# A change to a kernel

A Trainium2 kernel in raw Bass. Each change is traced through the code before it is run; then its result is given, and at the end why.

## The inputs

From the reference program:

~~~python
D_MODEL = 2048
BATCH = 1
SEQ = 512
DEPTH = 1
N_MIXERS = 3
HEAD_DIM = 64
N_HEADS = D_MODEL // HEAD_DIM
BRANCH = N_HEADS * HEAD_DIM
N_KV_A = N_HEADS // 8
KV_A = N_KV_A * HEAD_DIM
WINDOW = 128
BLOCK = 128
NORM_EPS = 1e-6
NEG = -1e30
A_COLS = BRANCH + 2 * KV_A + BRANCH
B_COLS = 4 * BRANCH
C_COLS = 4 * BRANCH + N_HEADS
DEPTH_2 = 2
MEM_TOKENS = 256
EPS = 1e-6
ROPE_THETA = 10000.0
Q_BLOCK = 128
MLA_HEADS = D_MODEL // 256
QK_NOPE_DIM = 128
QK_ROPE_DIM = 64
QK_HEAD_DIM = QK_NOPE_DIM + QK_ROPE_DIM
V_HEAD_DIM = 128
Q_LORA_RANK = D_MODEL // 4
KV_LORA_RANK = D_MODEL // 8
MLA_WIDTH = MLA_HEADS * V_HEAD_DIM
CONV_WIDTH = D_MODEL // 4
CONV_K = 3
MEM_HEADS = 4
MEM_HEAD_DIM = D_MODEL // 16
MEM_WIDTH = MEM_HEADS * MEM_HEAD_DIM
MIX_WIDTH = MLA_WIDTH + CONV_WIDTH + MEM_WIDTH
IN_SPLITS = (Q_LORA_RANK, KV_LORA_RANK, QK_ROPE_DIM, CONV_WIDTH, CONV_WIDTH, CONV_WIDTH, MEM_WIDTH, MIX_WIDTH)
_drawn_inputs = setup_inputs
def setup_inputs(seed=0):
    out = dict(first_inputs(seed))
    for name, value in second_inputs(seed + 1).items():
        if name != "x":
            out[name + "_2"] = value
    return out
def setup_inputs(seed=0):
    import zlib
    import numpy as np
    out = dict(_drawn_inputs(seed))
    spreads = {}
    factors = {'q_norm_g_2': 8.0, 'kv_norm_g_2': 8.0, 'mem_norm_g_2': 8.0, 'post_norm_g_2': 3.068}
    for name, (base, spread) in spreads.items():
        noise = np.random.default_rng([zlib.crc32(name.encode()), seed]).standard_normal(out[name].shape)
        drawn = base * np.exp(spread * noise) if base else spread * noise
        out[name] = __import__('jax').numpy.asarray(drawn.astype(out[name].dtype))
    for name, factor in factors.items():
        out[name] = (out[name] * factor).astype(out[name].dtype)
    return out
~~~

## The kernel

This version passes the check below. Parts that the changes do not touch are left out, as marked.

~~~python
# ... lines 1 to 4 stand in the diff
    from concourse import mybir
    F32, F32R, I32 = mybir.dt.float32, mybir.dt.float32r, mybir.dt.int32
    ACT = mybir.ActivationFunctionType
    ALU = mybir.AluOpType
    AX = mybir.AxisListType
    P = 128
    D, S, MEM = 2048, 512, 256
    KT, TB, MB = D // P, S // P, MEM // P
    EPS = 1e-6
    CW = KT * P
# ... lines 15 to 18 left out
    LAYERS, MLA, MH, CT = 2, 8, 4, 4
    WO, MEMORY, QL, KVL, KPE, CONV, QM, HEAD = 0, 16, 25, 29, 31, 32, 44, 48
    N2 = HEAD + 3 * MLA
    KEYS, VALUES, MVT = (1, 3, 5, 7), (8, 0, 2, 4, 6), (4, 3, 3, 3, 3)
    MEMS = (5, 4)
    MW = [MVT[VALUES.index(n)] * 512 if n in VALUES else CW for n in range(len(KEYS + VALUES))]
# ... lines 25 to 43 left out
    def chunk2(l, p, i=0, stride=0):
        slot = p % 2
        memory = p // N2 + (p % N2 >= QL)
        n = l * N2 + (N1 + p) + i * stride
        uses = l * (N2 // 2) + (N1 // 2 + p // 2) + i * (stride // 2)
        accs = l * (N2 // 2 - MEMS[slot]) + (N1 // 2 + p // 2 - memory * MEMS[slot]) + i * (stride // 2)
        return Chunk(n, slot, uses, accs, 2)
# ... lines 51 to 53 left out
    X_PARTS = (slice(0, 2), slice(2, 4), slice(4, 8), slice(8, 12), slice(12, 16))
    FIRST = (slice(0, 512), slice(512, 1024), slice(1024, 2048))
    POSTN, PREN, QN, KVN = 2, 3, 4, 5
    def norm_no(l, which):
        return l * 4 + which
# ... lines 59 to 65 stand in the diff
    EARLY = 5
    SPLIT_AT = (0, 1, 3, 4, 6, 7, 9, 10)
    def sq_no(l, which):
        return l * SQ_LAYER + (0, KT, 2 * KT, 2 * KT + QRT, SQ_LAYER)[which - 2]
    def loads_of(l, w):
        slot = w % XR
        return slot, l * len(range(slot, ODD, XR)) + (w // XR + 1)
    residual = nc.dram_tensor("residual", (LAYERS + 1, P, KT * S), F32, kind="Internal").ap()\
        .rearrange("l p c -> p l c")
    ctx = ExitStack()
    with ctx:
        free = [(nc.sbuf_base + 63) // 64 * 64]
        def sb(name, cols, dt=F32, at=None):
            if at is None:
                at = free[0]
                free[0] += (cols * 4 + 63) // 64 * 64
            return nc.alloc_sbuf_tensor_at(name, [P, cols], dt, offset=at)
        raw = [sb(f"raw{s}", CW) for s in range(2)]
        hi = [sb(f"hi{s}", CW, F32R) for s in range(2)]
        lo = [sb(f"lo{s}", CW, F32R) for s in range(2)]
        h_hi, h_lo = sb("h_hi", KT * S, F32R), sb("h_lo", KT * S, F32R)
        g = sb("g", KT * S)
        m0 = free[0]
        m_hi, m_lo = sb("m_hi", KT * MEM, F32R), sb("m_lo", KT * MEM, F32R)
        m1 = m0 + 4 * KT * MEM
        a0 = free[0]
        area = sb("area", 4096)
        cst = sb("cst", C_COLS)
        gn = sb("gn", GL + LAYERS * GN)
        snk = sb("snk", 2 * PAIRS)
        cs = sb("cs", S)
        zt = sb("zt", S, at=free[0])
        kr_hi = sb("kr_hi", S, F32R)
        r_mem = sb("r_mem", MEM)
# ... lines 100 to 106 stand in the diff
        angle, posi = sb("angle", 3 * S, at=m0), sb("posi", S, I32, at=m0 + 12288)
# ... lines 108 to 114 stand in the diff
        k_hi, k_lo = sb("k_hi", 640, F32R, at=a0), sb("k_lo", 640, F32R, at=a0 + 2560)
        vcur, q1 = sb("vcur", 512, at=a0 + 5120), sb("q1", 2 * S, F32R, at=a0 + 7168)
        k_lo_all = sb("k_lo_all", 2 * S, F32R, at=a0 + 11264)
        htmp, xr = sb("htmp", HT * S, at=a0), sb("xr", 2 * XR * S, at=a0)
        u = sb("u", S + 2, at=a0 + 4096)
        qacc, rxx = sb("qacc", S, at=a0 + 4096), sb("rxx", S, at=a0 + 2048)
        qm, ptm = sb("qm", 2 * S, at=a0), sb("ptm", MB * S, at=a0 + 4096)
        mv, mk = sb("mv", MB * 512, at=a0 + 8192), sb("mk", MH * MEM, at=a0 + 12288)
        qn_hi, kn_hi, v = sb("qn_hi", S, F32R, at=a0), sb("kn_hi", S, F32R, at=a0 + 2048), sb("v", TB * 256, at=a0 + 4096)
        prob2 = sb("prob2", TB * S, at=a0 + 8192)
        tz, sg = sq[:, 0:S], sq[:, S:2 * S]
        cv, cg = sq[:, 0:S], sq[:, S:2 * S]
        ident, ones = cst[:, IDENT:IDENT + P], cst[:, ONES:ONES + P]
# ... lines 128 to 133 stand in the diff
        sc = ctx.enter_context(nc.psum_tensor("sc", [P, 2048], F32))
        def bank(b, n=512, off=0):
# ... lines 136 to 141 stand in the diff
            return ctx.enter_context(nc.semaphore(name))
        loaded = [sem("loaded0"), sem("loaded1")]
        consts_in, pos_in, gains_in, window_in = (sem(f"{n}_in") for n in ("consts", "pos", "gains", "window"))
        x_in = [sem(f"x_in{c}") for c in range(len(X_PARTS))]
        first_in, hi_first, lo_first = [sem("first_in0"), sem("first_in1")], sem("hi_first"), sem("lo_first")
        memrows_in, memory_in, residual_in = sem("memrows_in"), sem("memory_in"), [sem(f"residual_in{n}") for n in range(XR)]
        x_last_in = [sem(f"x_last_in{c}") for c in range(4)]
        x_stored, stored, out_stored = sem("x_stored"), sem("residual_stored"), sem("out_stored")
        waited = sem("waited")
        hi_done, lo_done, chunk_done = sem("hi_done"), sem("lo_done"), sem("chunk_done")
        evacuated = [sem("evacuated0"), sem("evacuated1")]
        squared, added, sums_done, ms_done, rs_done = (
            sem(n) for n in ("squared", "added", "sums_done", "ms_done", "rs_done"))
        x_squared, x_added = sem("x_squared"), sem("x_added")
        diag_done, r_done, norm_link, half_set = (sem(n) for n in ("diag_done", "r_done", "norm_link", "half_set"))
        h_hi_done, h_even, h_odd, h_done = (sem(n) for n in ("h_hi_done", "h_even", "h_odd", "h_done"))
# ... lines 158 to 164 stand in the diff
        scores1, soft1_link, shift1, exp1, probs1 = (
            sem(n) for n in ("scores1", "soft1_link", "shift1", "exp1", "probs1"))
        turned1, pt1_act, pt1_dve, values1, tanh1, y1 = (
            sem(n) for n in ("turned1", "pt1_act", "pt1_dve", "values1", "tanh1", "y1"))
        lat_normed, lat_hi_done, lat_done = sem("lat_normed"), sem("lat_hi_done"), sem("lat_done")
        kr_link, kr_hi_done, conv_link, u_pad = (sem(n) for n in ("kr_link", "kr_hi_done", "conv_link", "u_pad"))
        scores_m, soft_m_link, shift_m, exp_m, probs_m, turned_m, ptm_done, values_m, om_done = (
            sem(n) for n in ("scores_m", "soft_m_link", "shift_m", "exp_m", "probs_m", "turned_m", "ptm_done", "values_m", "om_done"))
        qk_hi_done, rot_link, qr_hi_done, qk_done, v_done = (sem(n) for n in ("qk_hi_done", "rot_link", "qr_hi_done", "qk_done", "v_done"))
        scores2, soft2_link, shift2, exp2, probs2 = (sem(n) for n in ("scores2", "soft2_link", "shift2", "exp2", "probs2"))
        turned2, pt2_act, pt2_dve, values2, tanh2, gate_b, y_a, y_b = (
            sem(n) for n in ("turned2", "pt2_act", "pt2_dve", "values2", "tanh2", "gate_b", "y_a", "y_b"))
# ... lines 177 to 179 left out
        def _(sp):
            sp.dma_start(gn[:, :], gains).then_inc(gains_in, 16)
            def load(c, src, width=CW):
                if c.back is not None:
                    sp.wait_ge(lo_done, c.n + (1 - c.back))
                sp.dma_start(raw[c.slot][:, 0:width], src).then_inc(loaded[c.slot], 16)
            def load_x(c):
                part = slice(X_PARTS[c].start * S, X_PARTS[c].stop * S)
                sp.dma_start(g[:, part], xT[:, part]).then_inc(x_in[c], 16)
            def load_first(n):
                sp.dma_start(raw[0][:, FIRST[n]], w1[:, 0, FIRST[n]]).then_inc((first_in + loaded[0:1])[n], 16)
# ... lines 191 to 199 left out
            sp.dma_start(posi[:, :], pos.partition_broadcast(P)).then_inc(pos_in, 16)
            sp.dma_start(cst[:, :], consts).then_inc(consts_in, 16)
            load(chunk1(2), w1[:, 2, :])
            sp.dma_start(snk[:, :], sinks.partition_broadcast(P)).then_inc(window_in, 16)
            sp.dma_start(win[:, :], window).then_inc(window_in, 16)
            sp.dma_start(memrow0[:, :], mem[:, 0, :]).then_inc(memrows_in, 16)
            sp.dma_start(memrow1[:, :], mem[:, 1, :]).then_inc(memrows_in, 16)
            load(chunk1(3), w1[:, 3, :])
# ... lines 208 to 214 stand in the diff
                with sp.Fori(0, MEMORY // 2) as i:
                    for p in range(2):
                        load2(p, i, 2)
                for n, width in enumerate(MW):
                    load2(MEMORY + n, width=width)
# ... lines 220 to 223 left out
                with sp.Fori(0, MLA // 2) as i:
                    for j in range(6):
                        load2(HEAD + j, i, 6, HW[j // 3] if j % 3 == 0 else CW)
            for p in range(2):
                load(chunk2(LAYERS, p), w2[:, LAYERS * N2 + p, :])
# ... lines 229 to 234 stand in the diff
                pool.sem_inc(waited, 1)
            def add_square(to, no, slot):
                pool.wait_ge(squared, no + 1)
                pool.wait_ge(added, no + 2)
                pool.tensor_tensor(to[:, :], to[:, :], sq[:, tile(slot)], ALU.add).then_inc(added, 1)
            def add_first_squares(to, no):
                pool.wait_ge(squared, no + 2)
                pool.tensor_tensor(to[:, :], sq[:, 0:S], sq[:, S:2 * S], ALU.add).then_inc(added, 2)
            def add_squares(to, no, tiles):
                add_first_squares(to, no)
                with pool.Fori(1, tiles // 2) as i:
                    add_square(to, i * 2 + no, 0)
                    add_square(to, i * 2 + no + 1, 1)
            def root(no, n=TB):
                pool.wait_ge(ms_done, no + 1)
                pool.tensor_tensor(r[:, 0:n], ms[:, 0:n], half[:, 0:n], ALU.pow).then_inc(rs_done, 1)
            pool.sem_inc(added, 2)
            pool.memset(half, -0.5).then_inc(half_set, 1)
            pool.wait_ge(half_set, 1)
            pool.wait_ge(x_added, ODD + 1)
# ... lines 255 to 263 left out
            with pool.Fori(0, KVH // 2) as n:
                for j in range(2):
                    with pool.Fori(0, PAIRS // KVH) as m:
# ... lines 267 to 276 left out
                        pool.wait_ge(v_in, 1)
                        pool.wait_ge(values1, i + 1)
                        settle()
                        for half_ in HALVES:
# ... lines 281 to 291 stand in the diff
                add_squares(sqacc, sq_no(l, POSTN), KT)
                root(norm_no(l, POSTN))
                root(norm_no(l, PREN))
                add_squares(qacc, sq_no(l, QN), QRT)
# ... lines 296 to 305 stand in the diff
                pe.wait_ge(lo_done, c.n + 1)
                if c.back is not None:
                    pe.wait_ge(evacuated[c.slot], c.accs)
            def passes(to, w_hi, w_lo, x_hi, x_lo, first, last, w_moves=False):
                for n, (a, b) in enumerate(((w_hi, x_hi), (w_hi, x_lo), (w_lo, x_hi))):
                    a, b = (b, a) if w_moves else (a, b)
                    ins = pe.matmul(to, a, b, start=first and n == 0, stop=last and n == 2)
                return ins
# ... lines 314 to 316 left out
            def features_low_last(c, x_hi, x_lo):
                pe.wait_ge(hi_done, c.n + 1)
                if c.back is not None:
                    pe.wait_ge(evacuated[c.slot], c.accs)
                w_hi, w_lo, to = hi[c.slot], lo[c.slot], acc[c.slot][:, :]
# ... lines 322 to 324 left out
                pe.wait_ge(lo_done, c.n + 1)
# ... lines 326 to 378 left out
            def sums(count_on, squares, of=sqacc):
                pe.wait_ge(count_on, squares)
                for b in range(TB):
                    ins = pe.matmul(ov[0][:, b:b + 1], of[:, tile(b, P)], ones[:, 0:1], start=True, stop=True)
                ins.then_inc(sums_done, 1)
            def spread(no, to, n=S, diag=dg):
                pe.wait_ge(diag_done, no + 1)
                pe.matmul(to, ones, diag[:, 0:n], start=True, stop=True).then_inc(r_done, 1)
# ... lines 387 to 394 left out
            def scores_first(i):
                pe.wait_ge(q_split, i + 1)
                pe.wait_ge(kcur_done, i * 3 + 3)
                for b in range(TB):
                    for par in range(2):
                        to = bank(2 * par + b // 2, 256, b % 2 * 256)
# ... lines 401 to 450 left out
            def features_behind_y(l, p, before, last_values):
                c, d, lag = chunk2(l, p), chunk2(l, p + 1), KT // 2
                begin(c)
                for k in range(KT):
                    if k == 4:
                        last_values()
                    pe.wait_ge(y_done, before + (k + 1))
                    ins = k_tile(c, k, h_hi, h_lo, k == 0, k == KT - 1)
                    if k == KT - 1:
                        ins.then_inc(chunk_done, 1)
                    if k == lag:
                        pe.wait_ge(hi_done, d.n + 1)
                        pe.wait_ge(evacuated[d.slot], d.accs)
                    if k >= lag:
                        high(d, k - lag, k == lag)
                for k in range(KT - lag, KT):
                    high(d, k, False)
                pe.wait_ge(lo_done, d.n + 1)
                for k in range(KT):
                    ins = low(d, k, k == KT - 1)
                ins.then_inc(chunk_done, 1)
            def out_product(l):
                with pe.Fori(1, KT // 2) as i:
# ... lines 474 to 480 stand in the diff
                    pe.wait_ge(lo_done, ch.n + 1)
                    for k in range(KT):
                        if k == pause and meanwhile is not None:
                            meanwhile()
                        w, x = tile(k, P), tile(k, MEM)
                        ins = passes(to, hi[ch.slot][:, w], lo[ch.slot][:, w], m_hi[:, x], m_lo[:, x], k == 0, k == KT - 1)
                    ins.then_inc(chunk_done, 1)
                def memory_values(c):
                    ch = chunk2(l, MEMORY + VALUES[c])
                    first, last = VALUES[c] == min(VALUES), VALUES[c] == max(VALUES)
                    pe.wait_ge(lo_done, ch.n + 1)
# ... lines 492 to 497 left out
                    ins.then_inc(chunk_done, 1)
                pe.wait_ge(m_done, l * ODD + ODD)
# ... lines 500 to 591 left out
                def values_head(no, j):
                    turned_read(no)
                    pe.wait_ge(y_a, no)
                    for k in range(TB):
                        ins = pe.matmul(ov[0][:, :], v[:, (2 * k + j) * P:(2 * k + j + 1) * P], prob2[:, tile(k)], start=k == 0, stop=k == TB - 1)
                    ins.then_inc(values2, 1)
                def head(i, j, first=False, last=False):
                    no = l * MLA + (i * 2 + (j + 1))
                    hc = chunk2(l, HEAD + 3 * j, i, 6)
                    def end_of_memory():
                        pe.wait_ge(ptm_done, l * MH + MH)
                        values_mem(MH - 1)
                        project_pair(hc).then_inc(chunk_done, 1)
# ... lines 605 to 608 left out
                    if not first:
                        ins.then_inc(chunk_done, 1)
# ... lines 611 to 614 left out
                    features(chunk2(l, HEAD + 3 * j + 2, i, 6), h_hi, h_lo, meanwhile=[(12, lambda: turn_head(no))], last_reader=last)
                head(0, 0, True)
                pe.wait_ge(om_done, l * MH + (MH + 1))
                head(0, 1)
                with pe.Fori(1, MLA // 2 - 1) as i:
                    head(i, 0)
# ... lines 621 to 630 stand in the diff
                act.wait_ge(loaded[c.slot], (c.uses + 1) * 16)
                if c.back is not None:
                    act.wait_ge(chunk_done, c.n + (1 - c.back))
                act.activation(hi[c.slot][:, 0:width], raw[c.slot][:, 0:width], ACT.Copy).then_inc(hi_done, 1)
            def multiplied(c):
                act.wait_ge(chunk_done, c.n + 1)
            def square(src, no, slot):
                act.wait_ge(added, no + 1)
                act.activation(sq[:, tile(slot)], src, ACT.Square).then_inc(squared, 1)
            def y_hi_tile(t):
                act.activation(h_hi[:, tile(t)], g[:, tile(t)], ACT.Copy).then_inc(y_hi_done, 1)
            act.wait_ge(gains_in, 16)
            act.activation(r_rows[:, 0:1], gn[:, 0:1], ACT.Copy)
            def split_first(n):
                act.wait_ge((first_in + loaded[0:1])[n], 16)
                act.activation(hi[0][:, FIRST[n]], raw[0][:, FIRST[n]], ACT.Copy).then_inc(hi_first if n < 2 else hi_done, 1)
# ... lines 647 to 751 left out
            act.wait_ge(chunk_done, N1)
            y_hi_tiles(chunk2(0, WO + 1), lambda: act.wait_ge(y1, PAIRS + 1))
            def reload_residual(l, w):
                slot = w % XR
                act.dma_start(xr[:, tile(slot, 2 * S)], residual[:, col(l), tile(w, 2 * S)]).then_inc(residual_in[slot], 16)
            def output_tile(l, t, slot, c, nxt, width=CW):
                if nxt is not None:
                    split(nxt, width)
                multiplied(c)
                square(acc[c.slot][:, :], t + sq_no(l, POSTN), slot)
                act.activation(g[:, tile(t)], acc[c.slot][:, :], ACT.Copy).then_inc(evacuated[c.slot], 1)
# ... lines 763 to 784 stand in the diff
                    reload_residual(l, w)
                split(chunk2(l, MEMORY + 2), MW[2])
                for t in range(KT):
                    if t in SPLIT_AT[:6]:
                        n = 3 + SPLIT_AT.index(t)
# ... lines 790 to 792 left out
                    act.wait_ge(x_new, l * KT + (t + 1))
                    act.activation(h_hi[:, tile(t)], g[:, tile(t)], ACT.Copy, scale=gn[:, col(l * GN + (GL + PRE + t))])\
                        .then_inc(h_hi_done, 1)
                    if t % 2 == 1:
                        w = t // 2
                        act.dma_start(residual[:, col(l + 1), tile(w, 2 * S)], g[:, tile(w, 2 * S)]).then_inc(stored, 16)
# ... lines 799 to 873 left out
                def head(i, j, first=False, last=False):
# ... lines 875 to 906 left out
                    for b in range(2):
                        act.activation(prob2[:, :].rearrange("p (k q) -> p k q", k=TB)[:, :, tile(b, P)],
                                       bank(b).rearrange("p (k q) -> p k q", k=TB), ACT.Copy).then_inc(pt2_act, 1)
                    act.wait_ge(evacuated[gb.slot], gb.accs + 1)
                    act.activation(tz, dg[:, :], ACT.Tanh, scale=0.5).then_inc(tanh2, 1)
# ... lines 912 to 915 left out
                    head(i, 1)
                head(MLA // 2 - 1, 0)
                head(MLA // 2 - 1, 1, last=True)
                act.wait_ge(y_b, l * MLA + MLA)
# ... lines 920 to 935 stand in the diff
                dve.wait_ge(hi_done, c.n + 1)
                dve.tensor_tensor(lo[c.slot][:, 0:width], raw[c.slot][:, 0:width], hi[c.slot][:, 0:width].bitcast(F32),
                                  ALU.subtract).then_inc(lo_done, 1)
            class Links:
                def __init__(self, sem_, start):
                    self.sem, self.start, self.n = sem_, start, 0
                def then(self, ins):
                    self.n += 1
                    ins.then_inc(self.sem, 1)
                    dve.wait_ge(self.sem, self.start + self.n)
            def newton(no, link, n=TB):
                dve.wait_ge(rs_done, no + 1)
# ... lines 948 to 959 left out
            def token_norm(no, link, count, features_):
                dve.wait_ge(sums_done, count)
                norm(no, link, features_, ov[0][:, 0:TB])
# ... lines 963 to 969 left out
            def norm_links(l, which):
                return Links(norm_link, l * 21 + (8, 12, 17, 23, 29)[which - 2])
# ... lines 972 to 976 left out
            def split_first(n):
# ... lines 978 to 981 left out
                part = FIRST[n]
# ... lines 983 to 1144 left out
            def m_normed_pair(l, w):
                for n in range(2):
                    x = tile(w * 2 + n, MEM)
                    normed(area[:, x], area[:, x], gn[:, col(l * KT + (w * 2 + n) + MEMG)], r_mem[:, :]).then_inc(m_normed, 1)
            def m_lo_pair(l, w):
# ... lines 1150 to 1178 stand in the diff
                token_norm(norm_no(l, POSTN), norm_links(l, POSTN), l * 4 + 2, D)
                split(chunk2(l, MEMORY + 2), MW[2])
                dve.wait_ge(r_done, norm_no(l, POSTN) + 1)
                def x_sum(t):
                    slot, loads = loads_of(l, t // 2)
                    dve.wait_ge(scaled, l * KT + (t + 1))
                    dve.wait_ge(residual_in[slot], loads * 16)
                    dve.tensor_tensor(g[:, tile(t)], g[:, tile(t)], xr[:, tile(2 * slot + t % 2)], ALU.add).then_inc(x_new, 1)
                def h_low(t):
                    dve.wait_ge(h_hi_done, l * KT + (KT + t + 1))
                    dve.scalar_tensor_tensor(h_lo[:, tile(t)], g[:, tile(t)], gn[:, col(l * GN + (GL + PRE + t))],
                                             h_hi[:, tile(t)].bitcast(F32), ALU.mult, ALU.subtract).then_inc(h_done, 1)
# ... lines 1191 to 1312 left out
                def rotate_pair(src, link):
                    for half_ in HALVES:
                        dve.tensor_tensor(rot[half_, :], src[half_, :], cs[0:64, :], ALU.mult)
                    for at in range(0, P, 32):
                        from_, sin_ = (at ^ 32), 64 + at % 64
# ... lines 1318 to 1320 left out
                def head(i, j, first=False, last=False):
# ... lines 1322 to 1366 left out
                    for b in range(2, TB):
                        dve.tensor_copy(prob2[:, :].rearrange("p (k q) -> p k q", k=TB)[:, :, tile(b, P)],
                                        bank(b).rearrange("p (k q) -> p k q", k=TB)).then_inc(pt2_dve, 1)
                    dve.wait_ge(chunk_done, gb.n + 1)
                    dve.tensor_tensor(dg[:, :], acc[gb.slot][:, :], r_h, ALU.mult).then_inc(evacuated[gb.slot], 1)
# ... lines 1372 to 1374 left out
                    dve.scalar_tensor_tensor(dg[:, :], tz, 1.0, dg[:, :], ALU.add, ALU.mult).then_inc(gate_b, 1)
                    dve.wait_ge(gate_b, no)
                    x = tile(h)
                    dve.scalar_tensor_tensor(g[:, x], g[:, x], 0.5, dg[:, :], ALU.mult, ALU.mult).then_inc(y_b, 1)
                head(0, 0, first=True)
                head(0, 1)
                with dve.Fori(1, MLA // 2 - 1) as i:
                    head(i, 0)
                    head(i, 1)
# ... lines 1384 to 1400 stand in the diff
    from concourse import mybir
    from concourse.bass_utils import run_bass_kernel_spmd
    P, D, S, MEM, KT = 128, 2048, 512, 256, 16
    a = {k: np.asarray(x) for k, x in inputs.items()}
# ... lines 1405 to 1407 left out
    def chunk(w):
        k, c = w.shape
        return w.reshape(k // P, P, c).transpose(1, 0, 2).reshape(P, -1)
    def wide(w, tiles):
        k, c = w.shape
        return list(w.reshape(-1, tiles, P, c).transpose(0, 2, 1, 3).reshape(-1, P, tiles * c))
# ... lines 1414 to 1423 left out
    w1 = np.stack(keys + wide(wi[:, 2304:2560], 8) + [chunk(t) for t in tiles], axis=1)
    w2 = [chunk(a["w_out_a"][0][:, P * c:P * (c + 1)]) for c in range(16)]
    for l in range(2):
        wi, uq, ukv = a["w_in_2"][l], a["w_uq_2"][l], a["w_ukv_2"][l]
        col = lambda w, at: w[:, at:at + P]
        mv, at = a["w_mv_2"][l].reshape(KT, P, 512).transpose(1, 0, 2), 0
# ... lines 1430 to 1433 left out
        memory = [values[1], keys[0], values[2], keys[1], values[3], keys[2], values[4], keys[3], values[0]]
# ... lines 1435 to 1439 left out
        for h in range(8):
            q = uq[:, 192 * h:192 * (h + 1)]
            nxt = uq[:, 192 * (h + 1) + 128:192 * (h + 2)]
            q = chunk(np.concatenate([q, nxt], axis=1) if h % 2 == 0 else q[:, :128])
            parts = [q, chunk(ukv[:, 256 * h:256 * h + P])]
            if h % 2 == 0:
                parts.append(chunk(np.concatenate([ukv[:, 256 * n + P:256 * (n + 1)] for n in (h, h + 1)], axis=1)))
            parts.append(np.zeros((P, KT * P - sum(x.shape[1] for x in parts)), q.dtype))
# ... lines 1448 to 1454 stand in the diff
    gains += [per_partition(a["mem_norm_g_2"][l]) for l in range(2)]
    for l in range(2):
        gains += [per_partition(a[n][l]) for n in ("pre_norm_g_2", "q_norm_g_2", "kv_norm_g_2")]
        gains.append(a["conv_w_2"][l].reshape(3, 4, P).transpose(2, 1, 0).reshape(P, 12))
    row = np.arange(P)
    freq = (1.0 / (np.float32(10000.0) ** (np.arange(0, 64, 2, dtype=np.float32) / np.float32(64)))).astype(np.float32)
    slopes = (2.0 ** (-8.0 * np.arange(1, 33, dtype=np.float32) / 32)).astype(np.float32)
    consts = np.concatenate([
        np.eye(P, dtype=np.float32), np.ones((P, P), np.float32), np.broadcast_to(slopes, (P, 32)),
        freq[row % 32][:, None], np.where(row < 64, np.float32(np.pi / 2), np.float32(0))[:, None].astype(np.float32),
        np.where((row >= 64) & (row < 96), -1.0, 1.0)[:, None].astype(np.float32)], axis=1)
    dist = (row[:, None] + P - np.arange(2 * P)[None, :]).astype(np.float32)
    seen = (dist >= 0) & (dist < P)
    window = np.concatenate([np.where(seen & (np.arange(2 * P) >= P)[None, :], -dist, np.float32(-1e30))]
                            + [np.where(seen, -dist, np.float32(-1e30))] * 3, axis=1).astype(np.float32)
# ... lines 1470 to 1476 stand in the diff
    send, aps = {}, []
    for name, x in arrays.items():
        send[name + "_dram"] = np.ascontiguousarray(x)
        aps.append(nc.dram_tensor(name + "_dram", x.shape, mybir.dt.from_np(x.dtype), kind="ExternalInput").ap())
# ... lines 1481 to 1485 stand in the diff
~~~

## The check

Each version is built for the chip and then run in the instruction-level simulator with its race detector on. The run must end, and the outputs must be finite and agree with the reference within bounds. A version can fail by a data race, a semaphore race, a deadlock, NaN or inf, wrong values, a read of memory that it has not written, or a refusal by the build. The simulator fills memory that was never written with NaN and refuses most reads of bytes that still belong to an earlier tile. The race detector takes semaphore waits and drains, with what follows from them, as order. Queue order serves between TensorE's matmuls and transposes, except in the row-tile case below; on another engine it does not order a compute instruction's write after an earlier compute instruction's read, whatever the distance. It also counts as data races, when nothing orders them, two engines on one PSUM bank and 32-partition quadrant, reads included; two matmuls from different row tiles of one tiling mode into one bank and quadrant; and two Pool instructions in which different Q7 cores both read or both write the same 16 partitions, the cores being counted from each operand's start partition. A wait on an engine's compute instruction covers its earlier compute instructions. Most reads of SBUF or PSUM bytes last written under another tensor's name are refused, padding included.

## Change 1, to the kernel above

~~~diff
--- before.py
+++ after.py
@@ -1,4 +1,4 @@
-def build(nc, xT, memT, mem, pos, gains, sinks, consts, window, w1, w2, out):
+def build(nc, xT, memT, mem, pos, gains, gain_row, sinks, consts, window, w1, w2, out):
     from contextlib import ExitStack
     import numpy as np
     import concourse.bass as bass
@@ -59,7 +59,7 @@
     SQ_LAYER = KT + KT + QRT + KVRT
     ODD = KT // 2
     HT = 2
-    BY_POOL = (1, 2, 3, 5, 6, 7, 9, 10, 11, 13)
+    CG = D // 512
     XR = 3
     SQUARES = (10, 11, 12, 13, 8, 9, 14, 15, 0, 1, 2, 3, 4, 5, 6, 7)
     FIRST_SQUARES = SQUARES[:2]
@@ -100,7 +100,8 @@
         qr = sb("qr", S, F32R, at=free[0])
         sqacc, sq, dg = sb("sqacc", S), sb("sq", 2 * S), sb("dg", S)
         r_x, qt, r_h = sqacc, dg, g[:, (KT - 1) * S:KT * S]
-        st = sb("st", 80)
+        st = sb("st", 104)
+        post_row = (cs, zt, dg, sqacc)
         prob1, pt1 = sb("prob1", 2048, at=m0), sb("pt1", 2048, at=m0 + 8192)
         k_hi_all, vall = sb("k_hi_all", KVH * S, F32R, at=m1), sb("vall", TB * 256, at=m1 + 8192)
         win = sb("win", TB * 256, at=m1 + 12288)
@@ -108,7 +109,7 @@
         turns, memrow1 = sb("turns", S, I32, at=m0 + 14336), sb("memrow1", D, at=m1 + 2048)
         memrow0, sqx = sb("memrow0", D, at=a0 + 8192), sb("sqx", 4 * S, at=a0)
         kt = sb("kt", 2 * S, at=a0)
-        x_last = sb("x_last", KT * S, at=m0)
+        x_rows, x_piece = sb("x_rows", TB * D, at=m0), [sb(f"x_piece{n}", 4 * S, at=a0 + 8192 * n) for n in range(2)]
         prob_m = sb("prob_m", TB * MEM, at=m0 + 12288)
         qn_lo, kn_lo = sb("qn_lo", S, F32R, at=m0 + 12288), sb("kn_lo", S, F32R, at=m0 + 14336)
         kr_lo, rot = sb("kr_lo", S, F32R, at=m1 + 12288), sb("rot", S, at=m1 + 14336)
@@ -128,6 +129,7 @@
         ms, r, nt, half = st[:, 0:4], st[:, 4:8], st[:, 8:12], st[:, 12:16]
         mx, nm, ls, es, rl = (st[:, 16 + 8 * i:24 + 8 * i] for i in range(5))
         ss, r_rows = st[:, 56:58], st[:, 58:62]
+        ssq, tot = st[:, 80:96], st[:, 96:100]
         r_sq, r_scale, r_minus = (st[:, 64 + 4 * i:68 + 4 * i] for i in range(3))
         acc = [ctx.enter_context(nc.psum_tensor(f"acc{s}", [P, 512], F32)) for s in range(2)]
         ov = [ctx.enter_context(nc.psum_tensor(f"ov{s}", [P, 512], F32)) for s in range(2)]
@@ -136,6 +138,16 @@
             return sc[:, 512 * b + off:512 * b + off + n]
         def tile(t, n=S):
             return slice(t * n, (t + 1) * n) if isinstance(t, int) else bass.ds(t * n, n)
+        last_sums = [(acc[0][:, :], ov[1][:, :], acc[1][:, :], ov[0][:, :]), [bank(b) for b in range(TB)]]
+        def last_at(cg, b):
+            return last_sums[cg % 2][b]
+        def row_part(b, n):
+            return slice(b * D + n * 512, b * D + (n + 1) * 512)
+        def wait_row(engine, cg, b):
+            if b < TB - 1:
+                engine.wait_ge(row_done, cg * (TB - 1) + b + 1)
+            else:
+                engine.wait_ge(chunk_done, chunk2(LAYERS, cg * TB + b).n + 1)
         def col(c):
             return slice(c, c + 1) if isinstance(c, int) else bass.ds(c, 1)
         def sem(name):
@@ -158,7 +170,10 @@
         y_hi_done, y_done, h_half_read = sem("y_hi_done"), sem("y_done"), sem("h_half_read")
         mem_ss, r_mem_done = sem("mem_ss"), sem("r_mem_done")
         m_normed, m_hi_done, m_done, mk_in = (sem(n) for n in ("m_normed", "m_hi_done", "m_done", "mk_in"))
-        scaled, x_new, x_pool = sem("scaled"), sem("x_new"), sem("x_pool")
+        scaled, x_new = sem("scaled"), sem("x_new")
+        row_done, row_squared, row_scaled, row_link, row_ready = (
+            sem(n) for n in ("row_done", "row_squared", "row_scaled", "row_link", "row_ready"))
+        x_turned, post_row_in = sem("x_turned"), sem("post_row_in")
         rope_link, angle_done, sin_done, r_x_in = sem("rope_link"), sem("angle_done"), sem("sin_done"), sem("r_x_in")
         k_hi_in, k_lo_in, q_hi_done, q_split, sg_done = (sem(n) for n in ("k_hi_in", "k_lo_in", "q_hi_done", "q_split", "sg_done"))
         kcur_pad, kcur_done, vcur_done, v_in = sem("kcur_pad"), sem("kcur_done"), sem("vcur_done"), sem("v_in")
@@ -208,7 +223,7 @@
             with sp.Fori(2, N1 // 2) as i:
                 for j in range(2):
                     load(chunk1(j, i), w1[:, bass.ds(i * 2 + j, 1), :])
-            with sp.Fori(0, LAYERS) as l:
+            for l in range(LAYERS):
                 def load2(p, i=0, stride=0, width=CW):
                     c = chunk2(l, p, i, stride)
                     load(c, w2[:, bass.ds(c.n - N1, 1), 0:width], width)
@@ -229,6 +244,11 @@
             with sp.Fori(1, KT // 2) as i:
                 for p in range(2):
                     load(chunk2(LAYERS, p, i, 2), w2[:, bass.ds(i * 2 + (LAYERS * N2 + p), 1), :])
+            for n in range(2 * TB):
+                part = tile(n, D // 2)
+                sp.wait_ge(row_ready, n + 1)
+                sp.dma_start(out[:, part], g[:, part]).then_inc(out_stored, 16)
+            sp.wait_ge(out_stored, 2 * TB * 16)
         @block.gpsimd
         def _(pool):
             def settle():
@@ -281,11 +301,7 @@
                             pool.tensor_copy(vcur[:, :].rearrange("p (b d) -> p b d", b=TB)[:, :, half_],
                                              vall[:, :].rearrange("p (b d) -> p b d", b=TB)[:, :, tile(n * 2 + j, HD)])\
                                 .then_inc(vcur_done, 1)
-            def add_residual(t):
-                pool.wait_ge(scaled, LAYERS * KT + (t + 1))
-                pool.wait_ge(x_last_in[t // 4], 16)
-                pool.tensor_tensor(g[:, tile(t)], g[:, tile(t)], x_last[:, tile(t)], ALU.add).then_inc(x_pool, 1)
-            with pool.Fori(0, LAYERS) as l:
+            for l in range(LAYERS):
                 pool.wait_ge(y_hi_done, l * KT + KT)
                 settle()
                 pool.dma_start(area[:, :], memT).then_inc(memory_in, 16)
@@ -296,10 +312,17 @@
                 root(norm_no(l, QN))
                 add_first_squares(qacc, sq_no(l, KVN))
                 root(norm_no(l, KVN))
-            add_squares(sqacc, sq_no(LAYERS, POSTN), KT)
-            root(norm_no(LAYERS, POSTN))
-            for t in BY_POOL:
-                add_residual(t)
+            pool.wait_ge(y_hi_done, LAYERS * KT + KT)
+            for n in range(CG):
+                pool.dma_start(post_row[n][:, :], gain_row[tile(n, 512)].partition_broadcast(P)).then_inc(post_row_in, 16)
+            pool.wait_ge(stored, LAYERS * 16 * ODD)
+            for c in range(4):
+                if c >= 2:
+                    pool.wait_ge(x_turned, (c - 1) * 16)
+                pool.dma_start(x_piece[c % 2][:, :], residual[:, LAYERS, tile(c, 4 * S)]).then_inc(x_last_in[c], 16)
+            for b in range(TB):
+                pool.wait_ge(ms_done, norm_no(LAYERS, POSTN) + b + 1)
+                pool.tensor_tensor(r[:, b:b + 1], ms[:, b:b + 1], half[:, b:b + 1], ALU.pow).then_inc(rs_done, 1)
         @block.tensor
         def _(pe):
             def begin(c):
@@ -474,7 +497,7 @@
                     for p in range(2):
                         features(chunk2(l, WO + p, i, 2), h_hi, h_lo)
             features_behind_y(0, WO, 0, lambda: values_first(B))
-            with pe.Fori(0, LAYERS) as l:
+            for l in range(LAYERS):
                 out_product(l)
                 def memory_keys(c, to, pause=0, meanwhile=None):
                     ch = chunk2(l, MEMORY + KEYS[c])
@@ -621,10 +644,55 @@
                     head(i, 1)
                 head(MLA // 2 - 1, 0)
                 head(MLA // 2 - 1, 1, last=True)
-                features_behind_y(l, N2 + WO, l * KT + KT, lambda: values_head(l * MLA + MLA, 1))
-            out_product(LAYERS)
-            sums(added, sq_no(LAYERS, PREN) + 2)
-            spread(norm_no(LAYERS, POSTN), bank(0))
+                if l + 1 < LAYERS:
+                    features_behind_y(l, N2 + WO, l * KT + KT, lambda: values_head(l * MLA + MLA, 1))
+            def row_products(cg, kg, b):
+                c = chunk2(LAYERS, cg * 4 + kg)
+                for j in range(4):
+                    k = kg * 4 + j
+                    if cg == 0 and b == 0:
+                        pe.wait_ge(y_done, LAYERS * KT + k + 1)
+                    w, x = tile(j), slice(k * S + b * P, k * S + (b + 1) * P)
+                    ins = passes(last_at(cg, b), hi[c.slot][:, w], lo[c.slot][:, w], h_hi[:, x], h_lo[:, x],
+                                 k == 0, k == KT - 1, True)
+                return ins
+            for cg in range(CG - 1):
+                for kg in range(4):
+                    c = chunk2(LAYERS, cg * 4 + kg)
+                    pe.wait_ge(lo_done, c.n + 1)
+                    for b in range(TB):
+                        if cg == 0 and kg == 0:
+                            if b == 0 or b == 2:
+                                d = chunk2(LAYERS, b // 2)
+                                pe.wait_ge(evacuated[d.slot], d.accs)
+                            elif b == 1:
+                                values_head(LAYERS * MLA, 1)
+                            else:
+                                pe.wait_ge(y_a, LAYERS * MLA + 1)
+                        if cg >= 2 and kg == 0:
+                            pe.wait_ge(row_squared, (cg - 2) * TB + b + 1)
+                            pe.wait_ge(row_scaled, (cg - 2) * TB + b + 1)
+                        ins = row_products(cg, kg, b)
+                        if kg == 3 and b < TB - 1:
+                            ins.then_inc(row_done, 1)
+                    ins.then_inc(chunk_done, 1)
+            cg = CG - 1
+            for kg in range(2):
+                pe.wait_ge(lo_done, chunk2(LAYERS, cg * 4 + kg).n + 1)
+                for b in range(TB):
+                    if kg == 0:
+                        pe.wait_ge(row_squared, (cg - 2) * TB + b + 1)
+                        pe.wait_ge(row_scaled, (cg - 2) * TB + b + 1)
+                    ins = row_products(cg, kg, b)
+                ins.then_inc(chunk_done, 1)
+            for b, kg in ((0, 2), (1, 2), (0, 3), (1, 3), (2, 2), (2, 3), (3, 2), (3, 3)):
+                if b == 0:
+                    pe.wait_ge(lo_done, chunk2(LAYERS, cg * 4 + kg).n + 1)
+                ins = row_products(cg, kg, b)
+                if b == TB - 1:
+                    ins.then_inc(chunk_done, 1)
+                elif kg == 3:
+                    ins.then_inc(row_done, 1)
         @block.scalar
         def _(act):
             def split(c, width=CW):
@@ -763,22 +831,19 @@
             def m_hi_pair(l, w):
                 act.wait_ge(m_normed, l * KT + (w * 2 + 2))
                 act.activation(m_hi[:, tile(w)], area[:, tile(w)], ACT.Copy).then_inc(m_hi_done, 1)
-            def output(l, more):
+            def output(l):
                 output_tile(l, 0, 0, chunk2(l, WO), None)
                 output_tile(l, 1, 1, chunk2(l, WO + 1), chunk2(l, WO + 2))
-                if more:
-                    m_hi_pair(l, 0)
+                m_hi_pair(l, 0)
                 with act.Fori(1, KT // 2 - 1) as i:
                     for j in range(2):
                         output_tile(l, i * 2 + j, j, chunk2(l, WO + j, i, 2), chunk2(l, WO + j + 1, i, 2))
-                    if more:
-                        m_hi_pair(l, i)
-                if more:
-                    m_hi_pair(l, ODD - 1)
+                    m_hi_pair(l, i)
+                m_hi_pair(l, ODD - 1)
                 output_tile(l, KT - 2, 0, chunk2(l, WO + KT - 2), chunk2(l, WO + KT - 1))
-                output_tile(l, KT - 1, 1, chunk2(l, WO + KT - 1), chunk2(l, MEMORY) if more else None, MW[0])
-            with act.Fori(0, LAYERS) as l:
-                output(l, True)
+                output_tile(l, KT - 1, 1, chunk2(l, WO + KT - 1), chunk2(l, MEMORY), MW[0])
+            for l in range(LAYERS):
+                output(l)
                 split(chunk2(l, MEMORY + 1), MW[1])
                 act.wait_ge(m_done, l * ODD + ODD)
                 for w in range(XR):
@@ -920,16 +985,18 @@
                 act.wait_ge(y_a, l * MLA + MLA)
                 act.sem_inc(waited, 1)
                 y_hi_tiles(chunk2(l, N2 + WO + 1), lambda: act.wait_ge(y_a, l * MLA + (MLA + 1)))
-            for c in range(4):
-                act.dma_start(x_last[:, tile(c, 4 * S)], residual[:, LAYERS, tile(c, 4 * S)]).then_inc(x_last_in[c], 16)
-            output(LAYERS, False)
-            for w in range(ODD):
-                by_pool = sum(t < 2 * w + 2 for t in BY_POOL)
-                act.wait_ge(x_new, LAYERS * KT + (2 * w + 2 - by_pool))
-                act.wait_ge(x_pool, by_pool)
-                act.dma_start(out[:, tile(w, 2 * S)], g[:, tile(w, 2 * S)]).then_inc(out_stored, 16)
-            act.wait_ge(out_stored, 16 * ODD)
-            act.wait_ge(stored, LAYERS * 16 * ODD)
+            def row_squares(cg):
+                for b in range(TB):
+                    wait_row(act, cg, b)
+                    if cg * TB + b >= 2:
+                        act.wait_ge(row_squared, cg * TB + b - 1)
+                    act.activation(sq[:, tile(b % 2)], last_at(cg, b), ACT.Square,
+                                   accum_out=ssq[:, b * CG + cg:b * CG + cg + 1]).then_inc(row_squared, 1)
+            for p in range(2, KT):
+                split(chunk2(LAYERS, p))
+                if p % 4 == 1:
+                    row_squares(p // 4 - 1)
+            row_squares(CG - 1)
         @block.vector
         def _(dve):
             def split(c, width=CW):
@@ -1150,29 +1217,25 @@
                 dve.wait_ge(m_hi_done, l * ODD + (w + 1))
                 dve.tensor_tensor(m_lo[:, tile(w)], area[:, tile(w)], m_hi[:, tile(w)].bitcast(F32),
                                   ALU.subtract).then_inc(m_done, 1)
-            def output(l, memory):
+            def output(l):
                 split(chunk2(l, WO + 2))
-                if memory:
-                    dve.wait_ge(memory_in, l * 16 + 16)
-                    m_normed_pair(l, 0)
-                    m_normed_pair(l, 1)
+                dve.wait_ge(memory_in, l * 16 + 16)
+                m_normed_pair(l, 0)
+                m_normed_pair(l, 1)
                 with dve.Fori(1, KT // 2 - 1) as i:
                     split(chunk2(l, WO + 1, i, 2))
-                    if memory:
-                        m_normed_pair(l, i + 1)
+                    m_normed_pair(l, i + 1)
                     split(chunk2(l, WO + 2, i, 2))
-                    if memory:
-                        m_lo_pair(l, i - 1)
+                    m_lo_pair(l, i - 1)
                 split(chunk2(l, WO + KT - 1))
-                if memory:
-                    m_lo_pair(l, ODD - 2)
-                    m_lo_pair(l, ODD - 1)
-                    split(chunk2(l, MEMORY), MW[0])
+                m_lo_pair(l, ODD - 2)
+                m_lo_pair(l, ODD - 1)
+                split(chunk2(l, MEMORY), MW[0])
             dve.wait_ge(r_mem_done, 1)
             def x_scaled(t, l):
                 normed(g[:, tile(t)], g[:, tile(t)], gn[:, col(l * KT + (t + POST))], bank(0)).then_inc(scaled, 1)
-            with dve.Fori(0, LAYERS) as l:
-                output(l, True)
+            for l in range(LAYERS):
+                output(l)
                 split(chunk2(l, MEMORY + 1), MW[1])
                 for c in (chunk2(l, QL), chunk2(l, QL + 1)):
                     dve.wait_ge(evacuated[c.slot], c.accs)
@@ -1384,17 +1447,42 @@
                 head(MLA // 2 - 1, 0)
                 head(MLA // 2 - 1, 1, last=True)
                 y_lo_tiles(l * KT + KT, chunk2(l, N2 + WO + 1), lambda: y_head(l * MLA + MLA, KT - 1))
-            output(LAYERS, False)
-            for c in (chunk2(LAYERS, KT), chunk2(LAYERS, KT + 1)):
-                dve.wait_ge(evacuated[c.slot], c.accs)
-            token_norm(norm_no(LAYERS, POSTN), norm_links(LAYERS, POSTN), LAYERS * 4 + 2, D)
-            dve.wait_ge(r_done, norm_no(LAYERS, POSTN) + 1)
-            for t in range(KT):
-                x_scaled(t, LAYERS)
-                if t not in BY_POOL:
-                    dve.wait_ge(scaled, LAYERS * KT + (t + 1))
-                    dve.wait_ge(x_last_in[t // 4], 16)
-                    dve.tensor_tensor(g[:, tile(t)], g[:, tile(t)], x_last[:, tile(t)], ALU.add).then_inc(x_new, 1)
+            def turn_x(c, a):
+                dve.wait_ge(x_last_in[c], 16)
+                from_ = x_piece[c % 2][32 * a:32 * a + 32, :].rearrange("p (t b q i) -> p t b q i", t=4, b=TB, q=4)
+                for q in range(4):
+                    to = x_rows[32 * q:32 * q + 32, :].rearrange("p (b t a j) -> p t b a j", b=TB, t=KT, a=4)
+                    dve.transpose(to[:, 4 * c:4 * c + 4, :, a, :], from_[:, :, :, q, :]).then_inc(x_turned, 1)
+            def scale_rows(cg, b):
+                wait_row(dve, cg, b)
+                part = row_part(b, cg)
+                dve.tensor_tensor(g[:, part], last_at(cg, b), post_row[cg][:, :], ALU.mult).then_inc(row_scaled, 1)
+            dve.wait_ge(post_row_in, CG * 16)
+            pieces = [(c, a) for c in range(4) for a in range(4)]
+            for p in range(2, KT):
+                split(chunk2(LAYERS, p))
+                if p % 4 == 1:
+                    for b in range(TB):
+                        scale_rows(p // 4 - 1, b)
+                elif p > 2:
+                    for c, a in pieces[:2]:
+                        turn_x(c, a)
+                    del pieces[:2]
+            link = Links(row_link, 0)
+            for b in range(TB):
+                scale_rows(CG - 1, b)
+                no, one = norm_no(LAYERS, POSTN) + b, slice(b, b + 1)
+                dve.wait_ge(row_squared, (CG - 1) * TB + b + 1)
+                link.then(dve.tensor_reduce(tot[:, one], ssq[:, b * CG:(b + 1) * CG], AX.X, ALU.add))
+                dve.tensor_scalar(ms[:, one], tot[:, one], 1.0 / D, EPS, ALU.mult, ALU.add).then_inc(ms_done, 1)
+                dve.wait_ge(rs_done, no + 1)
+                link.then(dve.scalar_tensor_tensor(nt[:, one], r[:, one], r[:, one], ms[:, one], ALU.mult, ALU.mult))
+                link.then(dve.tensor_scalar(nt[:, one], nt[:, one], -0.5, 1.5, ALU.mult, ALU.add))
+                link.then(dve.tensor_tensor(r[:, one], r[:, one], nt[:, one], ALU.mult))
+                for n in range(2):
+                    part = tile(2 * b + n, D // 2)
+                    dve.scalar_tensor_tensor(g[:, part], g[:, part], r[:, one], x_rows[:, part], ALU.mult, ALU.add)\
+                        .then_inc(row_ready, 1)
 def kernel(**inputs):
     import numpy as np
     import concourse.bacc as bacc
@@ -1448,7 +1536,8 @@
             out.append(np.concatenate(parts, axis=1))
             out += [chunk(col(wi, 2880 + P * h)), chunk(col(wi, 2880 + P * (8 + h)))]
         wo = np.concatenate([a["w_o_2"][l][1024:], a["w_o_2"][l][:1024]])
-        w2 += memory + out + [chunk(col(wo, P * c)) for c in range(16)]
+        w2 += memory + out
+        w2 += [chunk(col(wo, P * c)) for c in range(16)] if l == 0 else sum((wide(wo[:, 512 * c:512 * (c + 1)], 4) for c in range(4)), [])
     w2 = np.stack(w2, axis=1)
     gains = [per_partition(a["g_pre"][0]), per_partition(a["g_post"][0])]
     gains += [per_partition(a["post_norm_g_2"][l]) for l in range(2)]
@@ -1470,7 +1559,7 @@
     arrays = {
         "xT": turned(a["x"][0]), "memT": turned(a["mem_2"][0]),
         "mem": np.ascontiguousarray(a["mem_2"][0].reshape(2, P, D).transpose(1, 0, 2)),
-        "pos": a["positions_2"][0], "gains": np.concatenate(gains, axis=1), "sinks": a["sinks_a"][0],
+        "pos": a["positions_2"][0], "gains": np.concatenate(gains, axis=1), "gain_row": a["post_norm_g_2"][1], "sinks": a["sinks_a"][0],
         "consts": consts, "window": window, "w1": w1, "w2": w2,
     }
     nc = bacc.Bacc("TRN2", target_bir_lowering=False, num_devices=1)
@@ -1481,5 +1570,5 @@
     out = nc.dram_tensor("out_dram", (P, KT * S), mybir.dt.float32, kind="ExternalOutput").ap()
     build(nc, *aps, out)
     r = run_bass_kernel_spmd(nc, [send], core_ids=[0])
-    y = np.asarray(r.results[0]["out_dram"]).reshape(P, KT, S)
-    return np.ascontiguousarray(y.transpose(2, 1, 0).reshape(1, S, D))
+    y = np.asarray(r.results[0]["out_dram"]).reshape(P, S // P, D)
+    return np.ascontiguousarray(y.transpose(1, 0, 2).reshape(1, S, D))
~~~

### Trace

1. The hunks in order.
 - Signature: `gain_row` added.
 - Constants: `BY_POOL` removed, `CG = 4` added.
 - SBUF: `st` goes from 80 to 104 columns, and `post_row = (cs, zt, dg, sqacc)` is added. `x_last` is replaced by `x_rows` (m0, 32768 B) and two `x_piece` buffers (a0, a0+8192). `ssq` is st 80:96 and `tot` is 96:100.
 - PSUM: `last_sums` uses acc0, ov1, acc1, ov0 for even cg and the sc banks 0..3 for odd cg. `wait_row` is added.
 - Semaphores: `x_pool` is removed; `row_*`, `x_turned` and `post_row_in` are added.
 - SP: the layer loop is unrolled and eight output stores are added.
 - Pool: loads of gains and residual pieces, and one root per row block.
 - PE: the last product puts tokens on the partitions.
 - ACT: `output` loses `more`; `row_squares` is added.
 - DVE: `turn_x`, `scale_rows` and the row finish.
 - Host: weights packed with `wide`, `gain_row` sent, output reshaped.

2. SBUF space and overlap. `st` grows by 96 B. `x_rows` has 4*2048 columns, 32768 B, the size of the old `x_last` at m0. `x_piece[1]` ends at a0+16384, the end of `area`. Growth is small; no sum is made here. `ssq` begins at 80, and `r_minus` ends at 64+8+4 = 76, so they do not overlap.

3. Do the gain loads overwrite live `dg`, `cs`, `sqacc`, or `kr_hi` under `zt`? Pool waits for `y_hi_done` at 2*16+16 = 48, the last high tile. ACT reaches that tile only after `y_b` 16 and `y_a` 17, which follow the last head's scores, gate and values. DVE waits for `post_row_in` 64 = 4*16 before it reads them, and it reads `zt` under the name that the DMA wrote. Closed.

4. Residual pieces. `stored` reaches 2*8*16 = 256, which Pool waits for before it reads `residual[LAYERS]`. The target bytes held `v`, `prob2` and `qn_hi`, whose last PE reader is `values_head(16, 1)`, before `y_a` 17. Piece c=2 waits for `x_turned` 16, the four `a` times four `q` of piece 0; c=3 waits for 32. Two semaphores of different pieces are never mixed, since each c has its own.

5. Does the turn have the right indices? One piece column is t*512 + b*128 + q*32 + i, on partition 32a+j. The destination is partition 32q+i, column b*2048 + (4c+t)*128 + a*32 + j. For c=1, t=0, a=2, j=5, b=3 that is column 6144+512+64+5, feature 4*128+69 of token block 3. Correct. The 16 pairs of `pieces` are used at p = 3, 4, 6, 7, 8, 10, 11, 12; p=8 needs piece 2, for which 16 turns were finished at p=4. No cycle there.

6. The last DVE read of `x_rows` comes after transposes on the same queue. The turns precede split(15) on DVE; PE waits for its `lo_done`, then increments `row_done` or `chunk_done`, for which DVE waits. A wait on an engine's compute instruction covers its earlier compute instructions. Closed by that chain.

7. PE start, cg=0, kg=0. b=0 waits for `evacuated` of slot 0 and `y_done` 33..36. b=1 issues the last values, as the old k==4 point did after four tiles. b=2 waits for slot 1. b=3 waits for `y_a` 17 before it writes `ov[0]`. `accs` at (2, 0) equals that at (1, 72): 2*(36-5)+N1/2 for slot 0. The last readers of `ov[1]` are in lines left out, so nothing is claimed of them. At kg=3, `row_done` goes up for b=0..2, and `chunk_done` stands for b=3; `wait_row` gives cg*3+b+1 and chunk cg*4+3, which match. In the last group the order (0,3), (1,3), (2,3) keeps `row_done` at 10, 11, 12, and chunk 14 is counted at (3,2) before chunk 15 at (3,3).

8. Bank reuse: cg=2 writes the banks of cg=0 after `row_squared` b+1 and `row_scaled` b+1, and cg=3 waits for 4+b+1. Each PE write therefore follows both readers. This orders PE against ACT and DVE, which leaves open whether those two are ordered against each other.

9. Are the two readers of one bank ordered? ACT at p=5, after split(5), runs `wait_row(act, cg, b)` and then `act.activation(sq[:, tile(b % 2)], last_at(cg, b), ACT.Square, ...)`. DVE at p=5, after its own split(5), runs `wait_row(dve, cg, b)` and then `dve.tensor_tensor(g[:, part], last_at(cg, b), post_row[cg][:, :], ALU.mult)`. For cg=0, b=0 both wait for `row_done` 1, and both then read all 128 partitions of acc[0].
 - ACT's other wait is `row_squared` at cg*4+b-1, its own semaphore.
 - `row_scaled` is awaited only by PE, for cg 2 and 3.
 - DVE waits for `hi_done` of chunk 5, which ACT raises before its squares, so it covers none of them.
 - DVE's wait for `row_squared` (CG-1)*4+b+1 stands after `scale_rows(CG - 1, b)`, so in the last group the bank read comes before it.
 Nothing orders the two. The Trainium skill's PSUM page says that ScalarE reading with VectorE reading on one bank and quadrant raises a collision, at the same bytes or different ones, and can return wrong data. The stated check counts such reads too. The same pair occurs with b=1 on ov[1], with cg=1, b=0 on sc bank 0 (`row_done` 4), and in the last group with bank 0 at `row_done` 10.

10. Remaining places. In the row finish, `tot`, `nt` and `r` go through `link.then` or `rs_done`, and `ms` is covered by `ms_done`, Pool and `rs_done`. The final in-place write of `g` follows `scale_rows` of all groups: for b=0, cg=3, the later links on DVE cover the multiplication. The SP stores wait for `row_ready` n+1, and `out_stored` 128 = 8*16. `g` is first overwritten after `row_done` 1, which follows all sixteen `y_done`, so the h tiles have been read out. On the host, `wide(..., 4)` gives four k tiles of 512 columns per chunk, matching k = kg*4+j, and the output reshape (P, 4, D) matches `b*D`.

11. Weighing. Step 9 holds on every schedule as a missing order, in all sixteen row blocks, and the first comes at cg=0, b=0, before any output exists. The other checked counts and layouts agree. The forecast is a data race in the form of a PSUM bank conflict between ACT's `Square` and DVE's multiplication on `last_at(cg, b)`.

Verdict before the run: it fails with a data race (chance of passing: 5 in 100).

### Result

The version failed with a data race.

~~~text
PsumBankConflict: PSUM bank conflict (core 0): DVE READ(acc0) and the earlier Activation READ(acc0) both use PSUM bank 0, partitions 0-31, and nothing orders them: the earlier instruction is Activation instruction #980 and engine DVE is only synchronized with Activation instructions through #979.
Prior Instruction I-9422 : ACT Activation wait:S[row_done]>=1 out=[dt.float32@sq_70_set:[[1024, 128], [1, 512]], dt.float32@st_72_set+80:[[104, 128], [1, 1]]] in=[dt.float32@acc0_set:[[512, 128], [1, 512]], 0, 1, 0] func=ActivationFunctionType.Square  update:S[row_squared]++1
Current Instruction I-11873 : DVE TensorTensor wait:S[row_done]>=1 out=[dt.float32@g_57_set:[[8192, 128], [1, 512]]] in=[dt.float32@acc0_set:[[512, 128], [1, 512]], dt.float32@cs_64_set:[[512, 128], [1, 512]]] op=AluOpType.mult  update:S[row_scaled]++1
~~~

## Trying a fix

Step 9 found this: Activation's `Square` and DVE's `mult` in `scale_rows` both read `acc0` after `row_done` 1. DVE needs a wait on `row_squared` at this row block's count before its read. Placed in `scale_rows`, it covers all sixteen pairs.

~~~diff
--- before.py
+++ after.py
@@ -1456,4 +1456,5 @@
             def scale_rows(cg, b):
                 wait_row(dve, cg, b)
+                dve.wait_ge(row_squared, cg * TB + b + 1)
                 part = row_part(b, cg)
                 dve.tensor_tensor(g[:, part], last_at(cg, b), post_row[cg][:, :], ALU.mult).then_inc(row_scaled, 1)
~~~

ACT raises `row_squared` once per row block, so count `cg * TB + b + 1` marks exactly the square of the same bank. ACT's squares wait for PE and ACT's own earlier squares, never for `row_scaled` of the same group, and every chunk they need is split before DVE reaches the wait; no cycle results. The remaining risk is a second fault behind the first, in the row finish or in left-out readers of `ov[1]`; it looks small. Chance of passing: 82 in 100.

The patched version passed the check.

The pass confirms that a wait on the block's own `row_squared` count orders the two reads in all sixteen row blocks; the patched version was not run on a chip. The patch cures the fault. It gives up the overlap of `Square` and multiplication on one bank, and DVE can also no longer multiply a later row block while ACT still squares an earlier one in another bank. It makes the later `row_squared` wait in the last loop redundant. All these reads go through `scale_rows`, so no other printed place needs the same line.

## Why change 1 failed

The deciding rule is that two engines' accesses to one PSUM bank and quadrant need an order even when both are reads. It stands in the stated check and on the Trainium skill's PSUM page. Before the change, `output_tile` made ACT the reader of the accumulator for both the square and the copy to `g`, so no second engine read that bank beside it.

A chip can give wrong results where the two reads overlap: that page reports an error in 20 of 20 executes for overlapping ScalarE and VectorE reads, mostly with wrong data. This kernel on a chip: not run.

The trace in hindsight. The forecast was right, and step 9 decided it. Step 2 gives 96 B for the growth of `st`, which is 24 columns of 4 B; `sb` rounds each tensor up to 64 B, so the space taken goes from 320 to 448 B, 128 B more. Nothing in the result turns on that. The recounts agree: `accs` of (2, 0) and (1, 72) are both 62 + N1/2; `x_turned` gains 4*4 = 16 per piece; `row_done` is 4 at cg=1, b=0 and 10 to 12 in the last group. The result settles the doubt left in step 8. Step 7 left the readers of `ov[1]` open because their lines are not printed. The patched version passed, which supports that step, and the closures in steps 3 to 6 and 10, in the simulator only.

To carry over. When a change lets ScalarE and VectorE both read one PSUM bank and 32-partition quadrant, at the same bytes or not, look for waits that order one access after the other, directly or through other engines; a shared wait on the matmul lets both reads start together and orders nothing between them.
